# A change to a kernel

A Trainium2 kernel in Tile. Each change is traced through the code before it is run; then its result is given, and at the end why.

## The inputs

From the reference program:

~~~python
D_MODEL = 1024
BATCH = 1
SEQ = 1024
DEPTH = 1
DEC_BATCH = 8
DEC_SEQ = 1
PAST_LEN = 2048
PAGE_SIZE = 128
D_MIX = D_MODEL
D_RWKV = D_MIX // 2
D_ATTN = D_MIX - D_RWKV
HEAD_DIM = 64
H_RWKV = D_RWKV // HEAD_DIM
N_Q_HEADS = D_ATTN // HEAD_DIM
N_KV_HEADS = max(1, N_Q_HEADS // 4)
GQA_GROUP = N_Q_HEADS // N_KV_HEADS
D_KV = N_KV_HEADS * HEAD_DIM
D_DECAY_LORA = 32
D_AAA_LORA = 32
D_GATE_LORA = 96
D_SHIFT = 3 * D_RWKV + D_DECAY_LORA + D_AAA_LORA + D_GATE_LORA
D_IN_PROJ = D_SHIFT + D_ATTN + 2 * D_KV
WINDOW = 128
ATTN_BLOCK = 128
ROPE_DIM = HEAD_DIM // 4
ROPE_THETA = 500000.0
ATTN_SCALE = HEAD_DIM ** -0.5
D_FF = 4 * D_MODEL
RMS_EPS = 1e-6
LNX_EPS = 64e-5
NEG_INF = -1e30
kernel_name = 'hymba_rwkv7_swa_sink_decode_step'
_first_inputs = setup_inputs
~~~

The reference program's inputs, by name, type and shape:

~~~text
x_prompt: float32 [1, 1024, 1024]
x_sample: float32 [8, 1, 1024]
state_wkv: float32 [1, 8, 8, 64, 64]
state_shift: float32 [1, 8, 1, 1696]
cache_k_win: float32 [1, 8, 128, 2, 64]
cache_v_win: float32 [1, 8, 128, 2, 64]
norm_mix_w: float32 [1, 1024]
w_in: float32 [1, 1024, 2464]
mu_shift: float32 [1, 1696]
w0: float32 [1, 512]
w_decay_up: float32 [1, 32, 512]
a0: float32 [1, 512]
w_a_up: float32 [1, 32, 512]
w_g_up: float32 [1, 96, 512]
k_k: float32 [1, 512]
k_a: float32 [1, 512]
r_k: float32 [1, 8, 64]
ln_x_w: float32 [1, 512]
ln_x_b: float32 [1, 512]
q_norm_w: float32 [1, 64]
k_norm_w: float32 [1, 64]
sinks: float32 [1, 8]
w_out: float32 [1, 1024, 1024]
norm_ffn_w: float32 [1, 1024]
w_ffn_up: float32 [1, 1024, 4096]
w_ffn_down: float32 [1, 4096, 1024]
~~~

## The kernel

This version passes the check below. Parts that the changes do not touch are left out, as marked.

~~~python
import math
from contextlib import ExitStack
import numpy as np
import concourse.bacc as bacc
import concourse.bass as bass
import concourse.tile as tile
from concourse import mybir
from concourse.bass_utils import run_bass_kernel_spmd
F32 = mybir.dt.float32
F32R = mybir.dt.float32r
ALU = mybir.AluOpType
AF = mybir.ActivationFunctionType
AX = mybir.AxisListType
MUL, ADD, SUB, MAX, POW = ALU.mult, ALU.add, ALU.subtract, ALU.max, ALU.pow
NT = 1032
NP = 1024
NS = 8
# ... lines 18 to 23 stand in the diff
NEG = -1e30
CST = {}
def _consts():
    parts, off = [], 0
    def add(name, a):
        nonlocal off
        a = np.asarray(a, np.float32)
        b = np.zeros((128, a.shape[1]), np.float32)
        b[: a.shape[0]] = a
        CST[name] = (off, a.shape[1])
# ... lines 34 to 43 left out
        tt = np.arange(65)[None] - 1
# ... lines 45 to 52 left out
    x0 = np.broadcast_to(np.eye(16).reshape(1, 256), (64, 256))
# ... lines 54 to 85 left out
    d["w_out"] = tiles(g["w_out"][0])
    d["w_up"] = tiles(g["w_ffn_up"][0])
# ... lines 88 to 118 left out
    def half(v):
        return np.broadcast_to(v.reshape(v.shape[0], 8, 2, 32), (8, 8, 2, 32)).reshape(128, 32)
# ... lines 121 to 141 left out
    "o_vws": (8, 128, 128),
}
PAD = 0.03
HOT = 1
HOT0 = 0.3
# ... lines 147 to 157 stand in the diff
R = dict(s_back=2.73, s_X=5.89, s_solve=7.24, s_front=0, s_rest=7.46, s_evac=0.9, s_hprep=2.39, s_post=1.1, s_cons=0, s_w=0, s_wl=8.97, s_attn=5.31, s_dense=8.9, s_phase=7.89, mix_load=2.45, sample=5.62, decode=3.98, blocks=5.16, norm=3.48)
WIN = []
ENG = lambda nc: (nc.tensor, nc.vector, nc.scalar, nc.gpsimd, nc.sync)
def build(tc, A, stop=None):
    nc = tc.nc
    V, S, G, T, SP = nc.vector, nc.scalar, nc.gpsimd, nc.tensor, nc.sync
    PSUM = bass.MemoryType.PSUM
    es = ExitStack()
    def pool(name, side=None, space=None):
        kw = dict(reuse_waits="tile") if space is None else dict(space=space)
        if side:
            kw["side"] = side
# ... lines 170 to 198 stand in the diff
    def op(e, cost, outs, ins, fn, rows=None):
        return e, cost, names(outs), names(ins), fn, rows
    ticks, dmas, shape = {}, [0.0], [None]
    def finish(e, t, cost, rows):
        if e is SP:
            dmas[0] = max(t + 1.1, dmas[0]) + cost - 1.1
            return dmas[0]
        if e is T:
            first, last, active = rows
            if shape[0] != first:
# ... lines 209 to 216 left out
        e, cost, outs, ins = o[:4]
# ... lines 218 to 254 left out
    def size(a):
        n = 1
        for d in a.shape[1:]:
            n *= d
        return n
    def act(out, in_, func=AF.Copy, **kw):
        c = 0.05 if in_.name[0] == "p" else 0.1
        return op(S, c + size(out) / 1200 + 0.12 * ("accum_out" in kw) + 0.15 * hasattr(kw.get("scale"), "name") + 0.09 * hasattr(kw.get("bias"), "name"), [out] + ([kw["accum_out"]] if "accum_out" in kw else []),
                  [in_, kw.get("scale"), kw.get("bias")],
                  lambda: S.activation(out=out, in_=in_, func=func, **kw))
    def tt(e, out, a, b, o, more=0.0):
        c = 0.07 + size(out) / 960 if e is V else 0.1 + size(out) / 450 if o != POW else 0.25 + size(out) / 6
        return op(e, c + more, [out], [a, b], lambda: e.tensor_tensor(out=out, in0=a, in1=b, op=o), ports(out, a, b))
    def ts(e, out, a, s1, op0, s2=None, op1=None):
# ... lines 269 to 272 left out
    def stt(out, a, s, b, op0, op1):
        return op(V, (0.13 if hasattr(s, "name") else 0.07) + size(out) / 960, [out], [a, s, b],
                  lambda: V.scalar_tensor_tensor(out=out, in0=a, scalar=s, in1=b, op0=op0, op1=op1), ports(out, a, b))
# ... lines 276 to 288 left out
        t, free, now, first, active, outs, ins, fns = 0.0, {}, None, None, 0.0, [], [], []
# ... lines 290 to 317 left out
    def mm(out, lhsT, rhs, start=True, stop=True):
        return burst((out, lhsT, rhs, start, stop))
    def tr(out, in_, idn):
        return burst((out, in_, idn))
    def dma(out, in_):
        return op(SP, 1.1 + 4e-6 * out.shape[0] * size(out) / 0.36, [out], [in_], lambda: SP.dma_start(out, in_))
    def bc(ap, shape):
        return ap.to_broadcast(shape)
    streams, done = [], {}
    def spawn(rank, gen):
        streams.append([rank, gen, None, None])
# ... lines 329 to 343 left out
    HOLD = dict(d="s_evac", ffn="s_evac", e="s_attn", o="s_attn", a="s_front", y="s_rest")
# ... lines 345 to 392 left out
    own, held, free_at = {}, {}, [{} for _ in range(7)]
    def get(kind, shape, name):
        yield lambda on=HOLD.get(kind): held.get(kind, 0) < LIM[kind] and len(own) < 7
        i = min((i for i in range(7) if i not in own.values()), key=lambda i: max(free_at[i].values(), default=0.0))
        t = tl(pp_, shape, f"b{i}", 1, name)
        own[t.name] = i
        psums.add(t.name)
        kinds[t.name] = kind
        held[kind] = held.get(kind, 0) + 1
        return t
    def get2(kind, shape, name):
        yield lambda on=HOLD.get(kind): held.get(kind, 0) <= LIM[kind] - 2 and len(own) < 6
# ... lines 405 to 408 left out
    def put(t):
        i = own.pop(t.name)
        held[kinds[t.name]] -= 1
        free_at[i] = slot_use(t.name)
# ... lines 413 to 418 left out
    wp = es.enter_context(pool("w", "left"))
    rwc = es.enter_context(pool("rwc", "right"))
    hs_, rws, ats, rss, rfs = [ExitStack() for _ in range(5)]
    hp = hs_.enter_context(pool("h", "left"))
    xsp = es.enter_context(pool("xs", "right"))
    rp = rws.enter_context(pool("rw", "right"))
    ap_ = ats.enter_context(pool("attn", "right"))
    rsp = rss.enter_context(pool("rws", "right"))
    rf = rfs.enter_context(pool("rwf", "right"))
    x0 = [tl(rf, [128, 2, 256], t, b, "x0") for t, b in (("t", 2), ("t", 2), ("E2", 1), ("ff", 1))]
    XK = [x0[k // 2][:, k % 2, :] for k in range(8)] * 2
    def load_x():
        i = len(XK)
        if i < 64:
            c0, n = QS[i // 16]
# ... lines 434 to 441 stand in the diff
            else:
                late.append(dma(t, A[src]))
        return t
    for k in range(4):
        do(dma(x0[k], A["xT"][:, 2 * k:2 * k + 2, 0:256]))
    cst = persist(const, [128, sum(n for _, n in CST.values())], "cst", "cst", True)
    C = {k: cst[:, o:o + n] for k, (o, n) in CST.items()}
    ident = C["ident"]
    pf = persist(const, [128, PF["n"]], "pf", "pf", True)
    def par(n, i=0):
        return pf[:, PF[n] + i:PF[n] + i + 1]
# ... lines 453 to 456 left out
    W = []
    halves, raws, his = [], [], []
    def ffn_units():
        ups = [(g, f) for g in range(8) for f in range(4)]
        units = ups[:5]
        for g in range(8):
            units += [(g, None)] + ups[4 * g + 5:4 * g + 9]
        return units
    def w_list():
        for c in range(4):
            halves.extend((A[n][i], M) if M == 32 else (A[n][0, i], M) for i in range(2) for n, M in (("w_wl", 32), ("w_in", 128)))
            halves.extend((A["w_in"][m, i], 128) for m in list(range(1, 13)) + [17, 18, 13, 14, 15, 16] for i in range(2))
        w_out = [(A["w_out"][m, i], 128) for m in range(8) for i in range(2)]
        def ffn_w(units):
            for g, f in units:
                if f is None:
                    yield from [(A["w_down"][g, m], 128) for m in range(8)]
# ... lines 474 to 500 stand in the diff
        return W[j]
    evac = []
    def s_evac():
        i = 0
        while not done.get("last") or i < len(evac):
            yield lambda: len(evac) > i or done.get("last")
            if len(evac) > i:
                gen, ps = evac[i]
                for r in gen:
                    if r == "free":
# ... lines 511 to 525 left out
    def dense(M, n, x, consumer, last=None):
        ps = yield from get("d", [M, n], "ps_d")
        for i in range(2):
            hi, lo = yield from weights()
            for j in range(4):
                k = 4 * i + j
                yield lambda on="s_hprep" if x is HH.get(0) or not MX else "mix_load" if x in MX.values() else "norm": len(x) > k
                xh, xl = x[k]
                yield mm(ps, hi[:, j, :], xh, start=(k == 0), stop=False)
                yield mm(ps, hi[:, j, :], xl, start=False, stop=False)
                yield mm(ps, lo[:, j, :], xh, start=False, stop=(k == 7))
                if last is not None:
                    done["hk"] = 8 * last + k + 1
            done["w"] += 1
        evac.append((consumer(n, ps), ps))
    def split(hi, lo, src, e=None):
        yield act(hi, src)
        yield tt(e or V, lo, src, hi.bitcast(F32), SUB)
    def rms_rs(pl, ssq, n, name):
        nb = (n + 127) // 128
        pr = yield from get("f", [128, nb], "ps_" + name)
# ... lines 547 to 553 stand in the diff
        return rs
    def rms_bc(rs, n, name):
        pb = yield from get("f", [128, n], "pb_" + name)
        for b in range((n + 127) // 128):
            w = min(128, n - 128 * b)
            yield mm(pb[:, 128 * b:128 * b + w], bc(rs[:, b:b + 1], [128, 128]), ident[:, 128 - w:])
        return pb
    HH = {}
    def rs_first():
        evens = [tl(hp, [128, 256], t, 2, "sq0") for t in ("hf", "hf", "P", "P")]
# ... lines 564 to 575 left out
        rs = tl(hp, [128, 4], "rs", 2, "rs_m0")[:, :2]
# ... lines 577 to 584 left out
        ps = yield from get("y", [128, 256], "warm")
# ... lines 586 to 590 left out
        ssq = tl(hp, [128, n], "ssq")
# ... lines 592 to 601 left out
    def hprep(c):
        c0, n = QS[c]
        rs = yield from (ssq_rs(c) if c else rs_first())
        pb = yield from rms_bc(rs, n, f"m{c}")
# ... lines 606 to 612 left out
        def scaled(k):
            hf = tl(hp, [128, n], "hf", 2, "hf")
            yield stt(hf, XK[16 * c + 8 + k], par("norm_mix_w", k), pbs, MUL, MUL)
            if c or k < XR:
                yield from load_x()
            return hf
        nxt = yield from scaled(0)
        for k in range(8):
# ... lines 621 to 625 left out
            if k < 7:
                nxt = yield from scaled(k + 1)
# ... lines 628 to 630 left out
        if c == 0:
            put(pb)
# ... lines 633 to 636 left out
    dv = tl(rwc, [128, 14 + 4 * 6], name="dv")
    kk4 = pf[:, PF["k_k"]:PF["k_k"] + 4]
    ka4 = pf[:, PF["k_a"]:PF["k_a"] + 4]
    fp = tl(rwc, [128, 4, 4], name="fp")
# ... lines 641 to 649 stand in the diff
    ps9 = persist(rwc, [128, 20, 9], "ps9")
    mixs = persist(rwc, [128, 8, 8], "mixs")
    pcol = persist(rwc, [128, 14, 2], "pcol")
    qb = persist(rwc, [128, 8, 8], "qb")
    krs = persist(rwc, [128, 8], "krs")
# ... lines 655 to 685 left out
    TW, AL, GL, XQ = {}, {}, {}, {}
    def shifted(c, rows, mui, dst_fn, i9):
        def consumer(n, ps):
            i = len(post)
            yield lambda on="s_post": done.get("post", 0) > i - 2
            P = tl(hp, [128, 1 + n], "P", 2)[:rows]
            yield act(P[:, 1:], ps)
            post.append(rest(n, P))
# ... lines 694 to 706 left out
    def lora(c):
# ... lines 708 to 733 left out
        ps = []
        for M in (32, 128):
            ps.append((yield from get("d", [M, n], "ps_d")))
        for i in range(2):
            j0 = done.setdefault("w", 0)
            for j in range(4):
                k = 4 * i + j
                yield lambda on="s_hprep": len(HH[c]) > k
                xh, xl = HH[c][k]
                for t in range(2):
                    yield lambda on="s_wl": len(W) > j0 + t
                    hi, lo = W[j0 + t]
                    yield mm(ps[t], hi[:, j, :], xh, start=(k == 0), stop=False)
                    yield mm(ps[t], hi[:, j, :], xl, start=False, stop=False)
                    yield mm(ps[t], lo[:, j, :], xh, start=False, stop=(k == 7))
            done["w"] += 2
        for t in range(2):
            evac.append((cons_[t](n, ps[t]), ps[t]))
    def pairs(c):
        n = QS[c][1]
# ... lines 754 to 760 stand in the diff
                        yield stt(xq[:, i, :], P[:, 0:256], mu, a[:, 0:256], MUL, ADD)
                        done["x", d] = i
                    yield from dense(128, n, HH[c], shifted(c, 128, 2 + 4 * j + p, dst, 4 * j + p))
    def ctile(name, bufs=2):
        return tl(ap_, [128, 264], name, bufs)
    def head_rs(sq, n, name):
        nb = n // 128
        pr = yield from get("f", [128, 3, 2], "ps_" + name)
        for b in range(nb):
            yield mm(pr[:, b, :], sq[:, 128 * b:128 * b + 128], C["sel2"])
        if n % 128:
            yield mm(pr[:8, nb, :], sq[:, 128 * nb:128 * nb + 8], C["sel2"])
        rs = tl(ap_, [128, 3, 2], "hrs", 2)
# ... lines 774 to 788 left out
    KR, KS, VT, QT = {}, {}, {}, {}
    cons = []
# ... lines 791 to 802 left out
        yield lambda on="s_cons": done.get("cons", 0) > k - QB
    def kcons(c):
        def consumer(n, ps):
            yield from slot(6 * c)
            sq, kw = ctile("qsq", QB), ctile("qw", QB)
            yield act(sq[:, :n], ps, AF.Square)
            yield act(kw[:, :n], ps)
            cons.append(rest(n, sq, kw))
# ... lines 811 to 836 left out
        def consumer(n, ps):
            yield from slot(6 * c + 1)
            vw = ctile("qw", QB)
            yield act(vw[:, :n], ps)
            cons.append(rest(n, vw))
# ... lines 842 to 852 left out
        def consumer(n, ps):
            yield from slot(6 * c + 2 + qt)
            sq, qw = ctile("qsq", QB), ctile("qw", QB)
            yield act(sq[:, :n], ps, AF.Square)
            yield act(qw[:, :n], ps, AF.Copy, scale=par("q_w"))
            cons.append(rest(n, sq, qw))
# ... lines 859 to 885 left out
        st = tl(ap_, [128, 6, 2, 2], f"st{qt % 2}", 2)
# ... lines 887 to 957 left out
        pl, (sh, b) = (rsp if tag in ("Ms", "Xs", "xt") else rf, FT[tag]) if tag in FT else (rp, BT[tag])
# ... lines 959 to 988 left out
        tw, al, xq = TW[q], AL[q], XQ[d]
        xr, xk, xv = [xq[:, j:j + 4:3, :] for j in range(3)]
        U = [(u, p0 + u, slice(128 * (p0 + u), 128 * (p0 + u) + 128)) for u in range(2)]
# ... lines 992 to 995 left out
        yield act(sg, pz, AF.Tanh, scale=0.5)
# ... lines 997 to 1018 left out
        yield lambda on="s_post": done.get(("x", d), -1) >= 5
# ... lines 1020 to 1055 left out
        yield lambda on="s_back": d < 2 or done.get(("back", d - 2))
# ... lines 1057 to 1073 left out
        yield lambda on="s_rest": d < 2 or done.get(("tail", d - 2))
# ... lines 1075 to 1115 left out
        yield act(Y, pY, AF.Copy, scale=C["low16"])
# ... lines 1117 to 1156 left out
        py = PY[d] = yield from get("y", [128, 2, 2, 2, 64], "py")
        def yo(c, u, h):
            return py[hr[(c + h) % 2], u, c // 2, h, :]
        uh = [(u, h) for u in range(2) for h in range(2)]
# ... lines 1161 to 1194 left out
        p0, bv, py = 2 * dd, sets[d]["bv"], PY[d]
# ... lines 1196 to 1232 left out
    def tails():
# ... lines 1234 to 1236 left out
        ps = yield from get("f", [128, 2, 128], "ps_kw")
# ... lines 1238 to 1245 left out
        yield dma(A["o_kwp"], kwt[:, 0, :])
        yield dma(A["o_kws"][:, 127, :], kwt[:8, 1, :])
    def decode(sp):
        kc = tl(sp, [128, 8, 128], "kc", 1)
        vc = tl(sp, [128, 8, 128], name="vc")
        yield dma(kc, A["ck_f"])
        yield dma(vc, A["cv_t"])
        yield cp(G, kc[:, :, 0], krs)
        mr = yield from mr_get(256, "kv9")
# ... lines 1255 to 1261 stand in the diff
        vd = tl(dram, [8, 128], name="vd")
        yield dma(vd, kv9[0:8, 1, :])
        yield dma(vc[0:1, :, :], vd.unsqueeze(0))
        mr_put(mr)
        pss = yield from get("f", [128, 64], "ps_ss")
        for b in range(8):
            yield mm(pss[:, 8 * b:8 * b + 8], kc[:, b, :], qb[:, b, :])
        ss = tl(sp, [128, 64], "kc", 1, "ss")
# ... lines 1270 to 1281 left out
        yield act(sp_, psT, AF.Exp, scale=0.125, bias=sst[:, 1:2], accum_out=sst[:, 4:5])
# ... lines 1283 to 1300 left out
    def blocks(j, E, St, w, kk, z, bvec, v, kn, r, sa, y):
        ov = lambda t: bc(t.unsqueeze(1), [128, 4, 64])
        oi = lambda t: bc(t.unsqueeze(2), [128, 4, 64])
        for hf in range(j, 8, 2):
# ... lines 1305 to 1312 left out
            yield tt(E, St, St, w, ADD)
            yield dma(A["o_wkvs"][:, 256 * hf:256 * hf + 256], St.rearrange("p i j -> p (i j)"))
            yield tt(E, w, St, ov(r), MUL)
            yield red(y[:, sl], w, ADD)
# ... lines 1317 to 1323 stand in the diff
        pd = tl(dram, [3, 8, 512], name="pd")
        for j in (0, 1, 2, 4):
            p9t = tl(sp, [9, 4, 128], "p9t", 1)
            i0 = 0 if j < 4 else 2
            ps = yield from get("f", [9, 4, 128], "ps_9")
            for i in range(i0, 4):
                yield mm(ps[:, i, :], ps9[:, 4 * j + i, :], ident)
            yield cp(V, p9t[:, i0:4, :], ps[:, i0:4, :])
# ... lines 1332 to 1357 left out
        for _, o in six:
# ... lines 1359 to 1367 left out
        yield act(z, z, AF.Tanh, scale=0.5)
        yield ts(V, z, z, 0.5 * CW, MUL, 0.5 * CW, ADD)
        yield act(z, z, AF.Exp, scale=-1.0)
        yield tt(G, a, a, s1[:, 7, :], ADD)
        yield act(a, a, AF.Tanh, scale=0.5)
        yield ts(V, a, a, 0.5, MUL, 0.5, ADD)
        kk = s1[:, 1, :]
# ... lines 1375 to 1403 left out
        ps = yield from get("f", [128, 1], "ps_m")
# ... lines 1405 to 1411 left out
        ps = yield from get("f", [128, 1], "ps_v2")
# ... lines 1413 to 1420 left out
        ps = yield from get("f", [32, 128], "ps_ys")
        yield tr(ps, y, ident)
        pv = ps.rearrange("i (b k h x) -> i b k h x", b=8, k=4, h=2)
        for h in range(2):
            for x in range(2):
                o = 64 * h + 32 * x
                yield cp(V, mixs[o:o + 32, 0:4, :], pv[:, :, :, h, x].rearrange("i b k -> i k b"))
        put(ps)
# ... lines 1429 to 1472 stand in the diff
            if c0 + n > NP:
                yield cp(G, X1(c, k)[:, NP - c0:], mixs[:, k, :])
            t = mx_tiles(c, k)
            yield from split(*t, X1(c, k))
            mx.append(t)
            if k % 2:
                yield dma(x1[c][k // 2], A["xT"][:, k - 1:k + 1, c0:c0 + n])
    def out_proj(c):
        c0, n = QS[c]
        ssq = tl(bm[0], [128, 264], "ssq", 2)
        def consumer(m):
            def f(n, ps):
                xm = X1(c, m)
                yield tt(V, xm, ps, xm, ADD)
                if m == 0:
                    yield act(ssq[:, :n], xm, AF.Square)
                else:
                    s_ = tl(bm[0], [128, 264], "sqt", 2)[:, :n]
# ... lines 1491 to 1497 stand in the diff
        done["mixed", c] = True
    def norm(c, ssq):
        n = QS[c][1]
        rs = yield from rms_rs(bm[0], ssq, n, f"f{c}")
        pb = yield from rms_bc(rs, n, f"f{c}")
        def scaled(k):
            hf = yield from mr_get(n, "hf2")
            yield stt(hf, X1(c, k), par("norm_ffn_w", k), pb, MUL, MUL)
# ... lines 1506 to 1512 stand in the diff
            yield tt(V, lo, hf, hi.bitcast(F32), SUB)
# ... lines 1514 to 1519 stand in the diff
            if c >= 2:
                yield lambda on="s_front": done.get(("system", 2 * c - 3)) and (c < 3 or done.get(("tail", 1)))
            yield from pairs(c)
            yield from kvq(c)
            done["kvq", c] = True
        for c in range(4):
            yield lambda on="s_phase": done.get("acts", 0) > c and c in MX
# ... lines 1527 to 1538 stand in the diff
        for d in range(8):
            yield lambda on="s_back": done.get("init") == 2 and done.get("post", 0) >= 14 * (d // 2) + 2 and (d < 3 or done.get(("back", d - 3)))
            yield from front(d)
    def s_solve():
        for d in range(8):
            yield lambda on="s_front": done.get(("system", d))
            yield from solve(d)
        done["xs"] = True
    def s_X():
        for d in range(8):
            yield lambda on="s_solve": done.get(("xd", d)) and (d < 2 or done.get(("back", d - 2)))
# ... lines 1550 to 1558 left out
    def s_attn(par_):
        for c in range(4):
            for qt in range(par_, 4, 2):
                yield lambda on="s_cons": done.get(("q", c, qt))
                yield from attn(c, qt)
                done["attn", c, qt] = True
                done["at"] = done.get("at", 0) + 1
        yield lambda: done["at"] == 16
        if par_:
            yield from tails()
            done["attn", 4] = True
    def s_phase():
# ... lines 1571 to 1577 stand in the diff
        done["acts"] = 1
# ... lines 1579 to 1683 stand in the diff
    spawn(R["s_front"], s_front())
    spawn(R["s_rest"], s_rest())
    spawn(R["s_evac"], s_evac())
    spawn(R["s_hprep"], s_hprep())
    spawn(R["s_hprep"], s_init())
    spawn(99, s_warm())
    spawn(R["s_post"], s_post())
    spawn(R["s_cons"], s_cons())
# ... lines 1692 to 1705 left out
    A = {}
    for n, a in arrays.items():
        A[n] = nc.dram_tensor("in_" + n, a.shape, F32, kind="ExternalInput").ap()
    for n, s in OUTS.items():
        A[n] = nc.dram_tensor(n, s, F32, kind="ExternalOutput").ap()
# ... lines 1711 to 1715 left out
    wp = r["o_wkvp"].reshape(1, 1, 8, 64, 64).transpose(0, 1, 2, 4, 3)
# ... lines 1717 to 1728 left out
    return tuple(np.ascontiguousarray(o) for o in outs)
# ... lines 1730 to 1734 left out
~~~

## The check

Each version is built for the chip and then run in the instruction-level simulator with its race detector on. The run must end, and the outputs must be finite and agree with the reference within bounds. A version can fail by a data race, a semaphore race, a deadlock, NaN or inf, wrong values, a read of memory that it has not written, or a refusal by the build. The simulator fills memory that was never written with NaN and refuses most reads of bytes that still belong to an earlier tile. Tile gives a tile its slot at its first write; tiles of one tag take their slots in the order in which the code first writes them, while other ready work may be reordered; a deadlock over slots is found when the kernel is built. The race detector takes semaphore waits and drains, with what follows from them, as order. Queue order serves between TensorE's matmuls and transposes, except in the row-tile case below; on another engine it does not order a compute instruction's write after an earlier compute instruction's read, whatever the distance. It also counts as data races, when nothing orders them, two engines on one PSUM bank and 32-partition quadrant, reads included; two matmuls from different row tiles of one tiling mode into one bank and quadrant; and two Pool instructions in which different Q7 cores both read or both write the same 16 partitions, the cores being counted from each operand's start partition. A wait on an engine's compute instruction covers its earlier compute instructions. Most reads of SBUF or PSUM bytes last written under another tensor's name are refused, padding included.

## Change 1, to the kernel above

~~~diff
--- before.py
+++ after.py
@@ -18,6 +18,7 @@
 QS = [(0, 256), (256, 256), (512, 256), (768, 264)]
 NQ = 256
 PIECES = [(0, 388), (388, 388)]
+PW = 388
 CW = math.exp(-0.5)
 RMS_EPS = 1e-6
 LNX_EPS = 64e-5
@@ -147,11 +148,12 @@
 MR = 2
 TICK = 10.24 / 3
 SWITCH = 0.095
-GA = 7
-WR, WH, SM, XR, QB = 5, 3, 3, 3, 2
+GA = 3
+GB = 4
+WR, WH, SM, XR, QB = 4, 3, 3, 3, 2
 INH = 1
 DB = -0.5
-LIM = dict(x=1, d=3, ffn=4, e=4, o=1, f=2, a=4, y=1)
+LIM = dict(x=1, d=3, ffn=6, e=4, o=1, f=2, a=4, y=1)
 SLACK = 2
 GW = 1.09
 BOOST = dict(s_wl=2.5, s_w=2.5, mix_load=2.51, s_hprep=0.5, s_evac=0, s_post=0.1, s_phase=0, norm=0, s_dense=2.5, s_cons=2.5, s_back=2.5, decode=1.36, s_attn=1.56, sample=99, s_rest=0, s_X=99)
@@ -170,29 +172,47 @@
         return tc.tile_pool(name=name, bufs=1, **kw)
     busy = {V: 0.6, S: 0.6, G: 0.6, T: 0.6, SP: 0.6}
     wrote, used, slots = {}, {}, {}
-    def tl(pl, shape, tag=None, bufs=1, name=None, dtype=F32):
+    wide = {}
+    def tl(pl, shape, tag=None, bufs=1, name=None, dtype=F32, part=None):
         kw = dict(tag=tag, bufs=bufs) if tag else {}
         t = pl.tile(shape, dtype, name=name or tag, **kw)
+        if part:
+            wide[t.name] = size(t), part
         if tag:
             old = slots.setdefault((id(pl), tag), [])
             if len(old) == bufs:
-                used[t.name] = slot_use(old.pop(0))
+                u = slot_use(old.pop(0))
+                for n in subs(t.name):
+                    used[n] = dict(u)
             old.append(t.name)
         return t
-    def slot_use(n):
-        u = dict(used.get(n, {}))
-        if n in wrote:
-            u[wrote[n][1]] = max(u.get(wrote[n][1], 0.0), wrote[n][0])
+    def subs(n):
+        if n not in wide:
+            return [n]
+        row, part = wide[n]
+        return [f"{n}/{i}" for i in range(-(-row // part))]
+    def slot_use(name):
+        u = {}
+        for n in subs(name):
+            for e, t in used.get(n, {}).items():
+                u[e] = max(u.get(e, 0.0), t)
+            if n in wrote:
+                t, e = wrote[n]
+                u[e] = max(u.get(e, 0.0), t)
         return u
-    wide = {}
     def names(aps):
         out = []
         for a in aps:
             if not hasattr(a, "name"):
                 continue
             if a.name in wide:
-                o = a.offset
-                out += [f"{a.name}/{c}" for c in (1, 2, 3) if o < QS[c][0] + QS[c][1] - NQ and QS[c][0] - NQ < o + size(a)]
+                row, part = wide[a.name]
+                if hasattr(a, "ap"):
+                    i = a.offset % row
+                    j = i + sum((n - 1) * st for st, n in list(a.ap)[1:])
+                    out += [f"{a.name}/{q}" for q in range(i // part, j // part + 1)]
+                else:
+                    out += subs(a.name)
             else:
                 out.append(a.name)
         return out
@@ -434,8 +454,8 @@
             XK.append(tl(hp, [128, n], "xk", XR, "xk"))
             yield dma(XK[i], A["xT"][:, i % 8, c0:c0 + n])
     late = []
-    def persist(pl, shape, name, src=None, now=False):
-        t = tl(pl, shape, name=name)
+    def persist(pl, shape, name, src=None, now=False, tag=None):
+        t = tl(pl, shape, tag, 1, name)
         if src is not None:
             if now:
                 do(dma(t, A[src]))
@@ -474,27 +494,83 @@
                 else:
                     yield from [(A["w_up"][4 * g + f, i], 128) for i in range(2)]
         units = ffn_units()
-        cut = units.index((GA - 1, None)) + 1
-        halves.extend(w_out + list(ffn_w(units[:cut])) + 3 * w_out + list(ffn_w(units[cut:] + units)))
+        a, b = [units.index((g - 1, None)) + 1 for g in (GA, GB)]
+        halves.extend(w_out + list(ffn_w(units[:a])) + w_out + list(ffn_w(units[a:b])) + 2 * w_out + list(ffn_w(units[b:])))
+        for g in range(8):
+            for q in range(2):
+                sums = {}
+                for n in ("11", "22", "21", "12"):
+                    halves.append((A["w_up"][4 * g + 2 * q + int(n[0]) - 1, int(n[1]) - 1], (n, sums)))
+                if g and not q:
+                    halves.extend([(A["w_down"][g - 1, m], 128) for m in range(8)])
+        halves.extend([(A["w_down"][7, m], 128) for m in range(8)])
     def s_fetch():
         for j, (src, M) in enumerate(halves):
-            yield lambda on="s_wl": len(W) > j - WR
-            raw = tl(wp, [128, 4, M], "wr", WR, "wraw")
+            yield lambda on="s_wl": done.get("raw", 0) > j - WR
+            raw = tl(wp, [128, 4, M if isinstance(M, int) else 128], "wr", WR, "wraw")
             yield dma(raw, src)
             raws.append(raw)
     def s_w():
+        n = 0
         for j, (src, M) in enumerate(halves):
-            yield lambda on="s_dense": len(raws) > j and done.get("w", 0) > j - WH
-            hi = tl(wp, [128, 4, M], "wh", WH, "whi", F32R)
-            yield act(hi, raws[j])
-            his.append(hi)
+            yield lambda on="s_dense": len(raws) > j
+            if isinstance(M, int):
+                yield lambda on="s_dense": done.get("w", 0) > n - WH
+                yield from half(raws[j])
+                n += 1
+                continue
+            name, f = M
+            f[name] = raws[j]
+            if name in ("11", "22"):
+                yield lambda on="s_dense": done.get("w", 0) > n - WH
+                yield from half(raws[j])
+                n += 1
+            if name == "21":
+                yield lambda on="norm": done.get("T")
+                for t, a, b, o in (("s3", "11", "21", SUB), ("s1", "21", "22", ADD), ("s2", "s1", "11", SUB)):
+                    f[t] = extra(t, "w" + t)
+                    yield tt(G if busy[G] + 0.7 < busy[V] else V, f[t], f[a], f[b], o)
+                for t in ("s2", "s1", "s3"):
+                    yield lambda on="s_dense": done.get("w", 0) > n - WH
+                    yield from half(f[t])
+                    n += 1
+            if name == "12":
+                yield lambda on="s_dense": done.get("w", 0) > n - WH
+                yield from half(f["12"])
+                n += 1
+                f["s4"] = extra("s4", "ws4")
+                yield tt(G if busy[G] + 0.7 < busy[V] else V, f["s4"], f["12"], f["s2"], SUB)
+                yield lambda on="s_dense": done.get("w", 0) > n - WH
+                yield from half(f["s4"])
+                n += 1
+    def half(raw):
+        M = raw.shape[2]
+        hi = tl(wp, [128, 4, M], "wh", WH, "whi", F32R)
+        yield act(hi, raw)
+        his.append((hi, raw))
     def s_wl():
-        for j, (src, M) in enumerate(halves):
+        j, n = 0, len(halves) + 3 * 16
+        while j < n:
             yield lambda on="s_w": len(his) > j
-            lo = tl(wp, [128, 4, M], "wl", WH, "wlo", F32R)
+            hi, raw = his[j]
+            lo = tl(wp, [128, 4, raw.shape[2]], "wl", WH, "wlo", F32R)
             e = G if busy[G] + GW < busy[V] and not done.get("solving") else V
-            yield tt(e, lo, raws[j], his[j].bitcast(F32), SUB)
-            W.append((his[j], lo))
+            yield tt(e, lo, raw, hi.bitcast(F32), SUB)
+            W.append((hi, lo))
+            done["raw"] = freed(j)
+            j += 1
+    def freed(j):
+        if not fr:
+            r = 0
+            for i, (src, M) in enumerate(halves):
+                if isinstance(M, int):
+                    r += 1
+                    fr.append(r)
+                elif M[0] == "11":
+                    fr.extend([r + x for x in (0, 0, 3, 3, 3, 3, 4)])
+                    r += 4
+        return fr[j]
+    fr = []
     def weights():
         j = done.setdefault("w", 0)
         yield lambda on="s_wl": len(W) > j
@@ -547,7 +623,7 @@
         for b in range(nb):
             o = min(128 * b, n - 128)
             yield mm(pr[:, b:b + 1], ssq[:, o:o + 128], C["ones"])
-        rs = tl(pl, [128, 4], "rs", 2, "rs_" + name)[:, :nb]
+        rs = tl(pl, [128, 4], *(("rs", 2) if pl is hp else ("rsf", 4)), "rs_" + name)[:, :nb]
         yield ts(V, rs, pr, 1.0 / 1024, MUL, RMS_EPS, ADD)
         put(pr)
         yield tt(G, rs, rs, bc(pm, [128, nb]), POW)
@@ -641,9 +717,9 @@
     fsc = lambda j, p: fp[:, j, p:p + 1]
     fof = lambda j, p: fp[:, 2 + j, p:p + 1]
     nkk, ha0 = [lambda p, o=o: dv[:, o + p:o + p + 1] for o in (14, 30)]
-    wdec = tl(rwc, [98, 512], name="wdec", dtype=F32R)
-    wa = tl(rwc, [128, 512], name="wa", dtype=F32R)
-    wg = persist(rwc, [96, 512], "wg", "w_g")
+    wdec = tl(rwc, [98, 512], "wdec", 1, dtype=F32R)
+    wa = tl(rwc, [128, 512], "wa", 1, dtype=F32R)
+    wg = persist(rwc, [96, 512], "wg", "w_g", tag="wg")
     ssf = persist(rwc, [128, 2, 8], "ssf", "ssf")
     sinks = persist(rwc, [128, 8], "sinks", "sinks")
     sinks_s = persist(rwc, [64, 1], "sinks_s", "sinks_s")
@@ -754,7 +830,7 @@
         yield from lora(c)
         for d in (2 * c, 2 * c + 1):
             yield lambda on="s_front": d < 3 or done.get(("front", d - 3))
-            xq = XQ[d] = tl(xsp, [128, 6, 256], "xq", 3)
+            xq = XQ[d] = tl(xsp, [128, 6, 260], "xq", 3)[:, :, 0:256]
             for p in range(2 * d - 4 * c, 2 * d - 4 * c + 2):
                 for j in range(3):
                     def dst(n, P, a, mu, d=d, xq=xq, i=3 * (p % 2) + j):
@@ -1255,7 +1331,7 @@
         ps = yield from get("f", [9, 2, 128], "ps_t9kv")
         for j in range(2):
             yield mm(ps[:, j, :], ps9[:, 16 + j, :], ident)
-        kv9 = mr[:9].rearrange("p (j f) -> p j f", j=2)
+        kv9 = mr[0:9].rearrange("p (j f) -> p j f", j=2)
         yield cp(V, kv9, ps)
         put(ps)
         yield dma(A["o_vws"][:, 127, :], kv9[0:8, 1, :])
@@ -1317,7 +1393,7 @@
         done["blk"] = done.get("blk", 0) + 1
     def sample(sp):
         tw, al, gl = TW[3], AL[3], GL[3]
-        s1 = tl(sp, [128, 8, 64], name="s1")
+        s1 = tl(sp, [128, 8, 64], "s1", 1)
         yield dma(s1, A["sp1"])
         s2 = tl(sp, [128, 4, 32], name="s2")
         yield dma(s2, A["sp2"])
@@ -1429,44 +1505,35 @@
         done["sample"] = True
     bm, hl, x1 = [None], [], []
     def new_x1(c, p):
-        x1.append([tl(p, [128, 2, QS[c][1]], name=f"x1_{c}_{k}") for k in range(4)])
+        x1.append([tl(p, [128, 2, QS[c][1]], f"x{c}{k}", 1, f"x1_{c}_{k}") for k in range(4)])
     def new_act0():
-        p = es.enter_context(pool("act0", "left"))
-        hl.append([tuple(tl(p, [128, QS[0][1]], name=f"a{t}0_{k}", dtype=F32R) for t in "hl") for k in range(8)])
+        p = mxp[0] = es.enter_context(pool("act0", "left"))
+        h = [tl(p, [128, w, 260], f"h{i}", 1, dtype=F32R, part=260) for i, w in enumerate((6, 6, 4))]
+        hl.extend([h[k // 3][:, 2 * (k % 3) + j, 0:QS[0][1]] for j in range(2)] for k in range(8))
         new_x1(0, p)
-    def new_wide():
-        p = es.enter_context(pool("wide", "right"))
-        for k in range(8):
-            hw.append([tl(p, [128, NT - NQ], name=f"w{t}_{k}", dtype=F32R) for t in "hl"])
-            wide.update((t.name, 1) for t in hw[k])
-        new_x1(2, p)
-        new_x1(3, p)
-    hw, mxp = [], {}
+    mxp = {}
     def mx_tiles(c, k):
         if c == 0:
-            return hl[0][k]
-        return [tl(mxp[c], [128, 264], f"m{t}{k}", 1, "mx" + t, F32R)[:, :QS[c][1]] for t in "hl"]
-    def nh_tiles(c, k):
-        o, n = QS[c]
-        return hl[0][k] if c == 0 else [t[:, o - NQ:o - NQ + n] for t in hw[k]]
+            return hl[k]
+        i = 0 if c < 3 else 16
+        return [tl(mxp[c], [128, 264 if c == 1 else PW], f"T{i + 2 * k + j}", 1, "mx" + "hl"[j], F32R)[:, :QS[c][1]] for j in range(2)]
     def X1(c, k):
         return x1[c][k // 2][:, k % 2, :]
-    mrs_ = {}
+    mrs_, mrt = {}, []
     def mr_get(n, name):
         yield lambda: len(mrs_) < MR
-        i = min(i for i in range(MR) if i not in mrs_.values())
-        t = tl(bm[0], [128, 264], f"mr{i}", 1, name)
-        mrs_[t.name] = i
-        return t[:, :n]
+        i = min(i for i in range(MR) if i not in mrs_)
+        mrs_[i] = True
+        return mrt[0][:, i, :n]
     def mr_put(t):
-        del mrs_[t.name]
+        del mrs_[t.offset % (MR * 264) // 264]
     MX, NH = {}, {}
     def mix_load(c):
         c0, n = QS[c]
         mx = MX[c] = []
         yield lambda: c == 0 or len(MX[c - 1]) == 8
         if c == 3:
-            yield lambda: done.get("sample") and done.get("decode") and done.get(("mixed", 1))
+            yield lambda: done.get("sample") and done.get("decode")
         for k in range(0, 8, 2):
             yield dma(x1[c][k // 2][:, :, 0:256], mixd[c][:, k:k + 2, :])
         for k in range(8):
@@ -1491,7 +1558,7 @@
                     yield act(s_, xm, AF.Square)
                     yield tt(V, ssq[:, :n], ssq[:, :n], s_, ADD)
                 if m == 7:
-                    spawn(R["norm"], norm(c, ssq))
+                    spawn(R["norm"], norm(c, ssq) if c == 0 else scales(c, ssq))
             return f
         for m in range(8):
             yield from dense(128, n, MX[c], consumer(m))
@@ -1506,7 +1573,7 @@
             return hf
         nxt = yield from scaled(0)
         for k in range(8):
-            hf, (hi, lo) = nxt, nh_tiles(c, k)
+            hf, (hi, lo) = nxt, hl[k]
             yield act(hi, hf)
             if k < 7:
                 nxt = yield from scaled(k + 1)
@@ -1514,6 +1581,142 @@
             mr_put(hf)
             NH.setdefault(c, []).append((hi, lo))
         put(pb)
+    RS, TT = {}, {}
+    def scales(c, ssq):
+        RS[c] = yield from rms_rs(bm[0], ssq, QS[c][1], f"f{c}")
+        if c == 3:
+            yield lambda on="norm": len(RS) == 3
+            yield from tokens()
+    def extra(i, name, shape=(128, 4, 128)):
+        p, tag = {"s1": (bm[1], "s1"), "s2": (bm[1], "p9t"), "s3": (rwc, "wdec"), "s4": (rwc, "wa"), "s5": (rwc, "wg")}[i]
+        return tl(p, list(shape), tag, 1, name)
+    def either(cost):
+        return G if busy[G] + cost < busy[V] else V
+    def tokens():
+        pbs = []
+        for p in range(2):
+            pb = yield from get("f", [128, PW], "pb_t")
+            for c, o, i, w in cover(p):
+                n = QS[c][1]
+                for b in range((n + 127) // 128):
+                    a, e, t = max(o, 128 * b), min(o + w, 128 * b + 128, n), min(128 * b, n - 128)
+                    if a < e:
+                        yield mm(pb[:, i + a - o:i + e - o], bc(RS[c][:, b:b + 1], [128, 128]), ident[:, a - t:e - t])
+            pbs.append(pb)
+        def keep(t, k, src):
+            j = 2 * (4 * TN.index(t) + k)
+            hi, lo = [tl(mxp[2], [128, PW], f"T{j + i}", 1, "t" + "hl"[i], F32R) for i in range(2)]
+            yield act(hi, src)
+            yield tt(either(0.5), lo, src, hi.bitcast(F32), SUB)
+            TT[t, k] = hi, lo
+        for k in range(4):
+            def scaled(kk, p, i):
+                t = extra(i, "b", (128, PW))
+                for c, o, i, w in cover(p):
+                    yield stt(t[:, i:i + w], X1(c, kk)[:, o:o + w], par("norm_ffn_w", kk), pbs[p][:, i:i + w], MUL, MUL)
+                return t
+            b11 = yield from scaled(k, 0, "s1")
+            yield from keep("b11", k, b11)
+            b12 = yield from scaled(k, 1, "s2")
+            b22 = yield from scaled(k + 4, 1, "s4")
+            t3 = extra("s5", "t3", (128, PW))
+            yield tt(either(0.5), t3, b22, b12, SUB)
+            yield from keep("b22", k, b22)
+            yield tt(either(0.5), b12, b12, b11, SUB)
+            b21 = yield from scaled(k + 4, 0, "s3")
+            yield from keep("t3", k, t3)
+            yield from keep("b21", k, b21)
+            yield tt(either(0.5), b22, b22, b12, SUB)
+            yield from keep("t1", k, b12)
+            yield tt(either(0.5), b21, b21, b22, SUB)
+            yield from keep("t2", k, b22)
+            yield from keep("t4", k, b21)
+        for pb in pbs:
+            put(pb)
+        done["T"] = True
+    TN = ("b11", "b21", "b22", "t1", "t2", "t3", "t4")
+    def pair(g, q, U):
+        flags = {}
+        def bank():
+            return (yield from get("ffn", [128, PW], "ps_d"))
+        def product(ps, t, start=True):
+            hi, lo = yield from weights()
+            for k in range(4):
+                yield lambda on="norm": (t, k) in TT
+                xh, xl = TT[t, k]
+                yield burst((ps, hi[:, k, :], xh, start and k == 0, False, True))
+                yield burst((ps, hi[:, k, :], xl, False, False, True))
+                yield burst((ps, lo[:, k, :], xh, False, k == 3, True))
+            done["w"] += 1
+        def temp(i, name):
+            return tl(mxp[0], [128, PW], f"x0{i}", 1, name)
+        def copied(ps, i, name):
+            flags[name] = t = temp(i, name)
+            yield act(t, ps)
+            flags[name, 0] = True
+        def out(m, p, a, b, free, flag=None):
+            c = flags[a] if (m, p) == (1, 0) else temp(2 + p, "c")
+            yield tt(V, c, flags[a], b, ADD)
+            if flag:
+                flags[flag] = True
+            for ps in free:
+                put(ps)
+            yield stt(c, c, 0.0, c, MAX, MUL)
+            i = 4 * g + 2 * q + m
+            if (g, 2 * q + m) not in U:
+                U[g, 2 * q + m] = hidden(i % 6)
+            uh, ul = U[g, 2 * q + m][p]
+            yield act(uh, c)
+            yield tt(either(0.5), ul, c, uh.bitcast(F32), SUB)
+            done["u", g, 2 * q + m, p] = True
+        a = yield from bank()
+        yield from product(a, "b11")
+        spawn(R["s_evac"], copied(a, 0, "p1"))
+        b = yield from bank()
+        yield from product(b, "t4")
+        yield lambda on="s_evac": flags.get(("p1", 0))
+        yield from product(a, "t2", False)
+        spawn(R["s_evac"], copied(a, 1, "u2"))
+        d = yield from bank()
+        yield from product(d, "t1")
+        yield lambda on="s_evac": flags.get(("u2", 0))
+        yield from product(a, "t3", False)
+        evac.append((copied(a, 2, "u3"), a))
+        evac.append((out(1, 1, "u3", d, [], "c22"), None))
+        evac.append((out(1, 0, "u3", b, [b]), None))
+        c = yield from bank()
+        yield from product(c, "b21")
+        evac.append((out(0, 0, "p1", c, [c]), None))
+        yield lambda on="s_evac": flags.get("c22")
+        yield from product(d, "b22", False)
+        evac.append((out(0, 1, "u2", d, [d]), None))
+    def hidden(i):
+        if i < 5:
+            p, tag, n = (xsp, "xq", 3) if i < 3 else (mxp[0], f"h{i - 3}", 1)
+            t = tl(p, [128, 4, 390], tag, n, "u", F32R, part=390)
+            return [[t[:, 2 * p + j, 0:PW] for j in range(2)] for p in range(2)]
+        t = tl(mxp[0], [128, 2, 390], "h2", 1, "u", F32R, part=390)
+        return [[t[:, j, 0:PW] for j in range(2)],
+                [tl(bm[0], [128, PW], "mr", 1, "u", F32R), tl(rwc, [128, PW], "wg", 1, "u", F32R)]]
+    def down(g, U):
+        for m in range(8):
+            hi, lo = yield from weights()
+            for p in range(2):
+                ps = yield from get("ffn", [128, PW], "ps_d")
+                for f in range(4):
+                    yield lambda on="s_evac": done.get(("u", g, f, p))
+                    uh, ul = U[g, f][p]
+                    yield mm(ps, hi[:, f, :], uh, start=(f == 0), stop=False)
+                    yield mm(ps, hi[:, f, :], ul, start=False, stop=False)
+                    yield mm(ps, lo[:, f, :], uh, start=False, stop=(f == 3))
+                evac.append((added(g, m, p, ps), ps))
+            done["w"] += 1
+    def added(g, m, p, ps):
+        for c, o, i, w in cover(p):
+            xm = X1(c, m)[:, o:o + w]
+            yield tt(V, xm, ps[:, i:i + w], xm, ADD)
+            if g == 7:
+                yield dma(A["o_y"][:, m, QS[c][0] + o:QS[c][0] + o + w], xm)
     def s_dense():
         for c in range(4):
             yield lambda on="s_hprep": c in HH
@@ -1527,12 +1730,19 @@
             yield from out_proj(c)
             if c == 0:
                 units = ffn_units()
-                cut = units.index((GA - 1, None)) + 1
+                a, b = [units.index((g - 1, None)) + 1 for g in (GA, GB)]
                 U = {}
-                yield from ffn(units[:cut], True, U)
-        yield from ffn(units[cut:], True, U)
-        yield lambda: done.get("up")
-        yield from ffn(units, False, {})
+                yield from ffn(units[:a], U)
+            if c == 1:
+                yield from ffn(units[a:b], U)
+        yield from ffn(units[b:], U)
+        U = {}
+        for g in range(8):
+            for q in range(2):
+                yield from pair(g, q, U)
+                if g and not q:
+                    yield from down(g - 1, U)
+        yield from down(7, U)
         done["last"] = True
     def s_front():
         yield from new_sets()
@@ -1571,7 +1781,9 @@
         yield lambda on="s_post": done.get(("kvq", 3)) and done.get("post", 0) == 56
         hs_.close()
         bm[0] = es.enter_context(pool("bm", "left"))
-        spawn(R["sample"], sample(es.enter_context(pool("smp", "left"))))
+        mrt.append(tl(bm[0], [128, MR, 264], "mr", 1, part=264))
+        bm.append(es.enter_context(pool("smp", "left")))
+        spawn(R["sample"], sample(bm[1]))
         yield lambda on="s_front": done.get(("front", 7))
         rfs.close()
         new_act0()
@@ -1579,105 +1791,69 @@
         spawn(R["mix_load"], mix_load(0))
         yield lambda on="s_solve": done.get("xs")
         rss.close()
-        yield lambda on="s_cons": done.get("cons") == 24
+        yield lambda on="s_attn": done.get(("attn", 4)) and done.get(("tail", 3))
+        ats.close()
         dec = ExitStack()
         spawn(R["decode"], decode(dec.enter_context(pool("dec", "right"))))
+        new_x1(1, es.enter_context(pool("act1", "left")))
+        m1 = ExitStack()
+        mxp[1] = m1.enter_context(pool("mx1", "left"))
+        done["acts"] = 2
+        spawn(R["mix_load"], mix_load(1))
         yield lambda on="decode": done.get("decode")
         dec.close()
-        yield lambda on="s_attn": done.get(("attn", 4)) and done.get(("tail", 3))
-        ats.close()
-        new_x1(1, es.enter_context(pool("act1", "left")))
-        m13 = ExitStack()
-        mxp[1] = mxp[3] = m13.enter_context(pool("mx13", "left"))
-        done["acts"] = 2
-        spawn(R["mix_load"], mix_load(1))
         yield lambda on="s_rest": done.get(("tail", 7))
         rws.close()
-        new_wide()
-        mxp[2] = m13.enter_context(pool("mx2", "left"))
+        yield lambda on="s_dense": done.get(("mixed", 1))
+        m1.close()
+        mxp[2] = mxp[3] = es.enter_context(pool("tok", "right"))
+        new_x1(2, mxp[2])
+        new_x1(3, mxp[2])
         spawn(R["mix_load"], mix_load(2))
         done["acts"] = 4
         spawn(R["mix_load"], mix_load(3))
-        yield lambda on="s_dense": done.get(("mixed", 3))
-        m13.close()
-        up.append(es.enter_context(pool("ffn", "right")))
-        done["up"] = True
-    up = []
     def cover(p):
         o, n = PIECES[p]
         for c in (1, 2, 3):
             a, b = max(o, QS[c][0] - NQ), min(o + n, QS[c][0] + QS[c][1] - NQ)
             if a < b:
                 yield c, a - QS[c][0] + NQ, a - o, b - a
-    def ffn(units, first, U):
-        kind = "d" if first else "ffn"
-        parts = [0] if first else [0, 1]
-        width = lambda p: QS[0][1] if first else PIECES[p][1]
-        def u_tiles(i, p):
-            if not first:
-                return [tl(up[0], [128, width(p)], f"{t}{p}", 5, t, F32R) for t in ("uh", "ul")]
-            if i % 3 == 0:
-                U["u"] = tl(xsp, [128, 6, 256], "xq", 3, "xu", F32R)
-            return [U["u"][:, 2 * (i % 3) + j, :] for j in range(2)]
-        def ucons(g, f, p):
+    def ffn(units, U):
+        n = QS[0][1]
+        def ucons(g, f):
             def consumer(n, ps):
-                uh, ul = U[g, f, p] = u_tiles(4 * g + f, p)
-                if first:
-                    r_ = u_ = tl(bm[0], [128, 264], "sqt", 2, "r")[:, :n]
-                else:
-                    r_, u_ = [tl(up[0], [128, n], t, 2) for t in ("r", "u")]
+                i = 4 * g + f
+                if i % 3 == 0:
+                    U["u"] = tl(xsp, [128, 6, 260], "xq", 3, "xu", F32R, part=260)
+                uh, ul = U[g, f] = [U["u"][:, 2 * (i % 3) + j, 0:n] for j in range(2)]
+                r_ = tl(bm[0], [128, 264], "sqt", 2, "r")[:, :n]
                 yield act(r_, ps, AF.Relu)
-                yield stt(u_, ps, 0.0, r_, MAX, MUL)
+                yield stt(r_, ps, 0.0, r_, MAX, MUL)
                 yield "free"
-                yield from split(uh, ul, u_)
-                done["u", g, f, p] = True
+                yield from split(uh, ul, r_)
+                done["u0", g, f] = True
             return consumer
-        def dcons(g, m, p):
-            def consumer(n, ps):
-                for c, o, i, w in [(0, 0, 0, n)] if first else cover(p):
-                    xm = X1(c, m)[:, o:o + w]
-                    yield tt(V, xm, ps[:, i:i + w], xm, ADD)
-                    if g == 7:
-                        yield dma(A["o_y"][:, m, QS[c][0] + o:QS[c][0] + o + w], xm)
-            return consumer
+        def dcons(g, m, ps):
+            xm = X1(0, m)
+            yield tt(V, xm, ps, xm, ADD)
+            if g == 7:
+                yield dma(A["o_y"][:, m, 0:n], xm)
         for g, f in units:
-            if f is None:
-                for m in range(8):
-                    hi, lo = yield from weights()
-                    for p in parts:
-                        n = width(p)
-                        ps = yield from get(kind, [128, n], "ps_d")
-                        for f in range(4):
-                            yield lambda on="s_evac": done.get(("u", g, f, p))
-                            uh, ul = U[g, f, p]
-                            yield mm(ps, hi[:, f, :], uh, start=(f == 0), stop=False)
-                            yield mm(ps, hi[:, f, :], ul, start=False, stop=False)
-                            yield mm(ps, lo[:, f, :], uh, start=False, stop=(f == 3))
-                        evac.append((dcons(g, m, p)(n, ps), ps))
-                    done["w"] += 1
-            elif first:
+            if f is not None:
                 yield lambda on="norm": 0 in NH
-                yield from dense(128, QS[0][1], NH[0], ucons(g, f, 0))
-            else:
-                w = []
-                for i in range(2):
-                    j = done["w"] + i
-                    yield lambda on="s_wl": len(W) > j
-                    w.append(W[j])
-                for p in parts:
-                    o, n = PIECES[p]
-                    cs = [c for c, *_ in cover(p)]
-                    ps = yield from get(kind, [128, n], "ps_d")
-                    for k in range(8):
-                        hi, lo = w[k // 4]
-                        j = k % 4
-                        yield lambda on="norm": all(len(NH.get(c, [])) > k for c in cs)
-                        xh, xl = [t[:, o:o + n] for t in hw[k]]
-                        yield mm(ps, hi[:, j, :], xh, start=(k == 0), stop=False)
-                        yield mm(ps, hi[:, j, :], xl, start=False, stop=False)
-                        yield mm(ps, lo[:, j, :], xh, start=False, stop=(k == 7))
-                    evac.append((ucons(g, f, p)(n, ps), ps))
-                done["w"] += 2
+                yield from dense(128, n, NH[0], ucons(g, f))
+                continue
+            for m in range(8):
+                hi, lo = yield from weights()
+                ps = yield from get("d", [128, n], "ps_d")
+                for f in range(4):
+                    yield lambda on="s_evac": done.get(("u0", g, f))
+                    uh, ul = U[g, f]
+                    yield mm(ps, hi[:, f, :], uh, start=(f == 0), stop=False)
+                    yield mm(ps, hi[:, f, :], ul, start=False, stop=False)
+                    yield mm(ps, lo[:, f, :], uh, start=False, stop=(f == 3))
+                evac.append((dcons(g, m, ps), ps))
+                done["w"] += 1
     spawn(R["s_back"], s_back())
     spawn(R["s_X"], s_X())
     spawn(R["s_solve"], s_solve())
~~~

### Trace

1. Hunks in order.
 - `PW = 388`; `GA, GB = 3, 4`; WR 5→4; LIM ffn 4→6.
 - `tl`/`names`/`slot_use` keep cost bookkeeping per part of a tile.
 - `persist` takes a tag.
 - `w_list`, `s_fetch`, `s_w`, `half`, `s_wl`, `freed` form Winograd weight sums.
 - `rs` becomes tag "rsf" with 4 buffers outside hp. `wdec`, `wa`, `wg`, `s1` get tags. `xq` rows grow 256→260.
 - `mr` becomes one tile of two rows. `hl`, x1 and mx tiles get reusable tags.
 - `scales`, `tokens`, `pair`, `hidden`, `down`, `added` replace the second FFN.
 - `s_dense` and `s_phase` are reordered, and `ffn` serves chunk 0 only.

2. Algebra. The weight sums are s1=A21+A22, s2=s1−A11, s3=A11−A21, s4=A12−s2. In `tokens`, t3=b22−b12 is emitted before b12 changes. Then b12−=b11 gives t1, b22−=b12 gives t2=b22−t1, and b21−=b22 gives "t4"=b21−t2. Bank a holds P1, then P1+s2·t2=U2, then U2+s3·t3=U3. C22=U3+s1·t1 and C21=U3+A22·(b21−t2). C11=P1+A12·b21 and C12=U2+s1·t1+s4·b22. All four match Winograd's form with the sign of t4 absorbed.

3. Does the order of halves match? `s_w` emits 11, 22, s2, s1, s3, 12, s4. `pair` consumes b11, t4, t2, t1, t3, b21, b22, which wants exactly those. The earlier list is w_out, units[:a], w_out, units[a:b], 2·w_out, units[b:]; `s_dense` runs c0, [:a], c1, [a:b], c2, c3, [b:]. Down weights follow the q=0 pair for g≥1 and come once more at the end on both sides. `n = len(halves) + 3 * 16`: 16 groups turn 4 raws into 7 halves, so it agrees.

4. Can raw slots deadlock with WR=4? Take group base r. "12" is raw r+3 and needs raw > r−1, that is r freed, which the preceding work gives. `freed` yields r,r,r+3,r+3,r+3,r+3,r+4. The s2 half exists only after all three sums were issued, so 11, 22 and 21 are used by then. "12" is kept until s4. Raw r+4 needs r+1 freed, met at s2. `s_w` stops at 21 on `done.get("T")`; everything T needs (out_proj 1, 2 and 3) has earlier halves. This closes.

5. Sum tiles have one buffer each. Next group's s3 is written after its 22 was halved, index n0+8, which needs w > n0+5. So the old s1, s2 and s3 were already split and used. s4 is likewise behind w.

6. PSUM. `copied(a,0,"p1")` reads a; the next accumulation waits for `flags.get(("p1", 0))`, so the read is traced first and Tile orders the write after it. The same holds for u2, and for d through "c22". The later products pass start False. The Trainium skill states that, transposes of 1- or 2-byte elements apart, only a first_mm matmul on that bank and quadrant clears the bits, and no other tile lives in bank a, so the sums add. At most four banks are live in a pair. `out` with `[d]` empty keeps d until C12, and a is freed by evac. Evac entries carry `None` as ps; the lines handling it are left out, though the mid-generator "free" suggests a guard. The sixth element of the `burst` tuples is also consumed in left-out lines. Neither can be judged.

7. Temporaries: `x00`..`x03` are the x1_0 tags, 512 floats against 388. Is an old x1_0 tile still needed? With d limited to 3 banks, obtaining m=7 means m≤4 of group 7 was evacuated and its o_y DMA issued, so x00 and x01 are finished. x02 and x03 are claimed through the evac queue, after the remaining dcons. Across pairs, p1 may be claimed before the old C11 read is traced. That read then sits on Vector with its inputs ready, while the Scalar copy waits for the release, so there is no cycle.

8. `out(1,0)` works in place in u3 (x02) after C22 read it. `out(0,0)` then takes a new x02, in queue order. The `stt(c, c, 0.0, c, MAX, MUL)` step gives relu squared, with both inputs in SBUF in one tile.

9. Hidden tiles: i%6 in 0..2 takes xq, 3 and 4 take h0 and h1, 5 takes h2 plus mr and wg. Sizes: 4·390=1560=6·260; 780≤1040; 388≤528; 388≤512. First trip allocates 1,0,3,2; then 5,4; after down(0) 7,6; then 9,8. The xq order is 1,0,2,7,6,8. At pair(2,0), 4..9 are alive, which is six, and U[0,*] has been consumed. mr's last use is norm(0) or decode, and wg's is t3 in `tokens`; both precede pair(1,0).

10. `tokens`. Pieces: piece 0 covers chunk 1 (256) and chunk 2 [0,132). Piece 1 covers chunk 2 [132,256) and chunk 3 (264). For chunk 3, b=2: t=136, a=256, e=264, so ident columns 120:128 select tokens 256..263, matching the `min(128*b, n-128)` used in `rms_rs`. Every column of 388 is written before `stt` reads it. That stt has one PSUM operand (pb), and the Pool operations see only SBUF. Two f banks equal the limit; norm(0) finished before units[:a] could, so nothing competes for ever. RS survive: "rsf" has 4 buffers for f0..f3.

11. T tags: index 2(4·6+3)+1=55, so 56 tiles. The c2 mix uses T0..15 and c3 T16..31. `keep` starts after three RS exist, so the out_proj matmuls reading them are traced. The scratch tags s1, p9t, wdec, wa and wg belong to sample, front or tail, and mix_load(3) waits for sample and is spawned after `("tail", 7)`, so they are dead.

12. `mr`: `t.offset % 528 // 264` recovers row 0 or 1. kv9 reads only the 9 partitions and 256 columns it wrote. Row reuse inside one tile is ordered by Tile's dependencies.

13. Pool order. On the right ats closes, dec opens and closes, rws closes, then tok opens. On the left act1 then mx1; mx1 closes after `("mixed", 1)`. out_proj(1) needs neither tok nor decode, so `s_phase` is not circular. chunk 3 has its own tags, hence the dropped wait on mixed 1 is covered.

14. tok = 56·1568+8192+8448 = 104448 bytes, with each tile padded to a multiple of 32. The old wide (49664+16640) plus ffn (31360+6272) is 103936, 512 less. The middle phase with dec, rws, act1 and mx1 involves unprinted sizes; attn is now closed before dec, which makes room. That total cannot be formed.

15. Weighing: no fault follows from the printed lines. The riskiest new access is the further accumulation into bank a after Scalar reads it, closed by `yield lambda on="s_evac": flags.get(("p1", 0))` plus tracked dependencies. What remains open is the unseen handling of the sixth burst element, of the `None` bank, and the middle-phase space. The version should pass.

Verdict before the run: it passes the check (chance of passing: 78 in 100).

### Result

The version deadlocked.

~~~text
DeadlockException: Deadlock detected!
Tile wraw_14284 (needed by I-14285, InstDMACopy from kernel.py::343) is waiting for a slot of tag 'wr' of pool 'w' (bufs=4); all of that tag's slots are held by wraw_14128, wraw_14195, wraw_14197, wraw_14199.
Tile p1_14212 (needed by I-14219, InstActivation from kernel.py::284) is waiting for a slot of tag 'x00' of pool 'act0' (bufs=1); all of that tag's slots are held by p1_14056.
If the tiles on a line above must be live at the same time, raise bufs= for their tag or give some of them another tag.
  line 1908, in kernel: nc = make(arrays)
  line 1887, in make: with tile.TileContext(nc, schedule_with_timeline_sim=True) as tc:
~~~

## Trying a fix

`p1_14212`, written by activation I-14219, waits for tag `x00`, held by the previous pair's `p1_14056`. That tile's last reader is the `tt` in `out(0, 0, "p1", c, [c])`, queued in `evac`. The next pair spawns `copied(a, 0, "p1")` as a stream of its own, which can pass that queue, and `flags` is new for each pair. The copy then stands before Scalar work, likely an `act(uh, c)` or a weight half, on which Vector work ahead of the old read depends. `wraw_14284` follows: raw `12`, likely `wraw_14128`, cannot be split. Step 7 wrongly took the old read as ready. The spawned copy set this off. A repair must put the old read before the new write. `u2` in `x01` has the same slip; `u3` is already ordered by `evac`.

~~~diff
--- before.py
+++ after.py
@@ -1652,4 +1652,7 @@
             return tl(mxp[0], [128, PW], f"x0{i}", 1, name)
         def copied(ps, i, name):
+            if i < 2:
+                yield lambda: not done.get(("temp", i))
+                done["temp", i] = True
             flags[name] = t = temp(i, name)
             yield act(t, ps)
@@ -1658,4 +1661,6 @@
             c = flags[a] if (m, p) == (1, 0) else temp(2 + p, "c")
             yield tt(V, c, flags[a], b, ADD)
+            if m == 0:
+                done["temp", p] = False
             if flag:
                 flags[flag] = True
~~~

Each spawned copy now waits until the previous reader of `x00` or `x01` is emitted, so every access to the old tile precedes the new first write. The waited entries were queued by the previous pair and need nothing of the next one, so the wait closes no cycle. No space is added. The risk is a second fault in the new FFN or a left-out line that the deadlock hid, such as the `burst` flag or values; that keeps the chance moderate. Chance of passing: 74 in 100.

The patched version passed the check.

The run bears out the missing order between a spawned copy and the old read; it does not show which waits close the cycle, and the patched version was not run on a chip. The `act(uh, c)` or weight half and `wraw_14128` are guesses, marked likely. "A repair must" is too strong: a further buffer for the tag might serve. The patch cures the fault and gives up the new copy's head start over `evac`. The `u2` half was not tested alone. The lines that run the streams and part of `s_evac` are left out, so that the new copy was emitted before the old read is inferred from the messages and from the patch.

## Why change 1 failed

The message shows the first with `bufs=1`, the check states the second, the third is how Tile generates releases, and the fourth is what `tc.manual_schedule`, under which the kernel runs its streams, does. Before the change the second FFN's `r` and `u` had two buffers each and were written and read within one consumer of the `evac` queue, so no later write could be emitted ahead of an earlier read.

On a chip. The build stops while the instructions are being ordered, so no program exists and nothing reaches a chip.

The trace in hindsight. Step 7 went wrong, on exactly the right spot. It saw that "p1 may be claimed before the old C11 read is traced" and then checked that read's inputs alone. The destination was not checked: `temp(2 + p, "c")` with p=0 is `x02`, a one-buffer tag holding the u3 that `out(1, 0, ...)` turns into c in place. Its release needs `act(uh, c)`, Scalar work that can be emitted after the new p1 copy, on that same engine. Following that one step would have shown a way in which the waits can close.

Step 8's "in queue order" is right for u3 and c, which go through `evac`; p1 and u2 are spawned, and that order does not cover them. Step 6 found the wait inside a pair on `("p1", 0)`, but that wait orders nothing across pairs; the patched version keeps its marks in `done`, which outlives a pair. Step 15 accordingly ranked the wrong risk.

To carry over. When a one-buffer temporary is written by a spawned stream but read from a separate queue, check that the next trip's write cannot be emitted before the last read; if it can, follow that reader's destination slot and engine as well as its inputs.
